# Scratch room in `u` for the DVE-and-DMA transposes of the recurrent input and its gate in the second block

A Trainium2 kernel in raw Bass, reviewed for correctness before it was run.

## The reference

~~~python
import math
import jax, jax.numpy as jnp
from jax import lax
import numpy as np
D_MODEL = 2048
BATCH = 1
SEQ = 256
DEPTH = 2
N_A_LAYERS = DEPTH // 2
N_B_LAYERS = DEPTH - N_A_LAYERS
MEM_LEN = 256
MEM_HEADS = 4
MEM_HEAD_DIM = 128
MEM_WIDTH = MEM_HEADS * MEM_HEAD_DIM
MIX_WIDTH = D_MODEL
POOL_WIDTH = MIX_WIDTH - MEM_WIDTH
POOL_WINDOWS = (2, 4, 8, 16)
N_POOL_GROUPS = len(POOL_WINDOWS)
POOL_GROUP = POOL_WIDTH // N_POOL_GROUPS
DIFF_HEAD_DIM = 64
DIFF_V_DIM = 2 * DIFF_HEAD_DIM
DIFF_HEADS = POOL_WIDTH // DIFF_V_DIM
DIFF_QK_WIDTH = DIFF_HEADS * DIFF_HEAD_DIM
DIFF_V_WIDTH = DIFF_HEADS * DIFF_V_DIM
KV_WIDTH = 2 * DIFF_QK_WIDTH + DIFF_V_WIDTH
ROPE_THETA = 500000.0
ROPE_DIM = DIFF_HEAD_DIM // 4
D_FF = 4 * D_MODEL
Q_BLOCK = 128
EPS = 1e-6
NEG_INF = -1e30
def rms_norm(x, g):
    xf = x.astype(jnp.float32)
    y = xf * lax.rsqrt(jnp.mean(xf * xf, axis=-1, keepdims=True) + EPS)
    return (y * g.astype(jnp.float32)).astype(x.dtype)
def rope_tables(seq):
    pos = jnp.arange(seq, dtype=jnp.float32)
    inv = ROPE_THETA ** (-(jnp.arange(ROPE_DIM // 2, dtype=jnp.float32) * 2.0) / ROPE_DIM)
    ang = pos[:, None] * inv[None, :]
    return jnp.cos(ang), jnp.sin(ang)
def partial_rope(t, cos, sin):
    half = ROPE_DIM // 2
    c = cos[None, :, None, :].astype(t.dtype)
    s = sin[None, :, None, :].astype(t.dtype)
    r1, r2, rest = t[..., :half], t[..., half:ROPE_DIM], t[..., ROPE_DIM:]
    return jnp.concatenate([r1 * c - r2 * s, r1 * s + r2 * c, rest], axis=-1)
def causal_multiscale_pool(u):
    B, S, _ = u.shape
    groups = u.astype(jnp.float32).reshape(B, S, N_POOL_GROUPS, POOL_GROUP)
    csum = jnp.cumsum(groups, axis=1)
    t = jnp.arange(S)
    outs = []
    for g, w in enumerate(POOL_WINDOWS):
        cg = csum[:, :, g]
        lag = jnp.pad(cg, ((0, 0), (w, 0), (0, 0)))[:, :S]
        count = jnp.minimum(t + 1, w).astype(jnp.float32)[None, :, None]
        outs.append((cg - lag) / count)
    mean = jnp.stack(outs, axis=2)
    return (mean - groups).astype(u.dtype)
def memory_cross_attention(q, mem, mem_norm_g, w_mem_kv, mq_g, mk_g):
    B, S, _ = q.shape
    M = mem.shape[1]
    mkv = rms_norm(mem, mem_norm_g) @ w_mem_kv
    k = mkv[..., :MEM_WIDTH].reshape(B, M, MEM_HEADS, MEM_HEAD_DIM)
    v = mkv[..., MEM_WIDTH:].reshape(B, M, MEM_HEADS, MEM_HEAD_DIM)
    q = rms_norm(q.reshape(B, S, MEM_HEADS, MEM_HEAD_DIM), mq_g)
    k = rms_norm(k, mk_g)
    s = jnp.einsum('bqhd,bkhd->bhqk', q, k).astype(jnp.float32) * (MEM_HEAD_DIM ** -0.5)
    p = jax.nn.softmax(s, axis=-1).astype(v.dtype)
    o = jnp.einsum('bhqk,bkhd->bqhd', p, v)
    return o.reshape(B, S, MEM_WIDTH)
def differential_attention(q1, q2, k1, k2, v, lam):
    B, S, H, dk = q1.shape
    dv = v.shape[-1]
    nb = S // Q_BLOCK
    scale = dk ** -0.5
    key_pos = jnp.arange(S)
    def blockify(t):
        return t.reshape(B, nb, Q_BLOCK, H, dk).transpose(1, 0, 2, 3, 4)
    def one_block(args):
        q1b, q2b, start = args
        q_pos = start + jnp.arange(Q_BLOCK)
        mask = key_pos[None, :] <= q_pos[:, None]
        def probs(qb, k):
            s = jnp.einsum('bqhd,bkhd->bhqk', qb, k).astype(jnp.float32) * scale
            return jax.nn.softmax(jnp.where(mask, s, NEG_INF), axis=-1)
        a = probs(q1b, k1) - lam * probs(q2b, k2)
        return jnp.einsum('bhqk,bkhd->bqhd', a.astype(v.dtype), v)
    starts = jnp.arange(nb) * Q_BLOCK
    out = lax.map(one_block, (blockify(q1), blockify(q2), starts))
    return out.transpose(1, 0, 2, 3, 4).reshape(B, S, H, dv)
def shared_kv(x, kv_norm, w_kv, k_norm, cos, sin):
    B, S, _ = x.shape
    kv = rms_norm(x, kv_norm) @ w_kv
    k1 = kv[..., :DIFF_QK_WIDTH].reshape(B, S, DIFF_HEADS, DIFF_HEAD_DIM)
    k2 = kv[..., DIFF_QK_WIDTH:2 * DIFF_QK_WIDTH].reshape(B, S, DIFF_HEADS, DIFF_HEAD_DIM)
    v = kv[..., 2 * DIFF_QK_WIDTH:].reshape(B, S, DIFF_HEADS, DIFF_V_DIM)
    k1 = partial_rope(rms_norm(k1, k_norm), cos, sin)
    k2 = partial_rope(rms_norm(k2, k_norm), cos, sin)
    return k1, k2, v
def squared_relu_mlp(h, w1, w2):
    z = jax.nn.relu(h @ w1)
    return (z * z) @ w2
def first_inputs(seed: int = 0) -> dict:
    key = jax.random.key(seed)
    ks = jax.random.split(key, 20)
    f32 = jnp.float32
    def nrm(k, shape, scale):
        return jax.random.normal(k, shape, f32) * scale
    def gain(k, shape, noise=0.02):
        return 1.0 + noise * jax.random.normal(k, shape, f32)
    return {
        'x': nrm(ks[0], (BATCH, SEQ, D_MODEL), 1.0),
        'mem': nrm(ks[1], (BATCH, MEM_LEN, D_MODEL), 1.0),
        'mix_norm': gain(ks[2], (DEPTH, D_MODEL)),
        'w_in': nrm(ks[3], (DEPTH, D_MODEL, MIX_WIDTH), D_MODEL ** -0.5),
        'w_out': nrm(ks[4], (DEPTH, MIX_WIDTH, D_MODEL), 0.5 * MIX_WIDTH ** -0.5),
        'mem_norm': gain(ks[5], (DEPTH, D_MODEL)),
        'w_mem_kv': nrm(ks[6], (DEPTH, D_MODEL, 2 * MEM_WIDTH), D_MODEL ** -0.5),
        'mem_q_norm': gain(ks[7], (DEPTH, MEM_HEAD_DIM)),
        'mem_k_norm': gain(ks[8], (DEPTH, MEM_HEAD_DIM)),
        'ffn_norm': gain(ks[9], (DEPTH, D_MODEL)),
        'w_ff1': nrm(ks[10], (DEPTH, D_MODEL, D_FF), D_MODEL ** -0.5),
        'w_ff2': nrm(ks[11], (DEPTH, D_FF, D_MODEL), 0.5 * D_FF ** -0.5),
        'pool_w': nrm(ks[12], (N_A_LAYERS, N_POOL_GROUPS, POOL_GROUP, POOL_GROUP), POOL_GROUP ** -0.5),
        'pool_scale': gain(ks[13], (N_A_LAYERS, POOL_WIDTH), 0.1),
        'kv_norm': gain(ks[14], (D_MODEL,)),
        'w_kv': nrm(ks[15], (D_MODEL, KV_WIDTH), D_MODEL ** -0.5),
        'k_norm': gain(ks[16], (DIFF_HEAD_DIM,)),
        'q_norm': gain(ks[17], (N_B_LAYERS, DIFF_HEAD_DIM)),
        'diff_lambda': nrm(ks[18], (N_B_LAYERS, 4, DIFF_HEAD_DIM), 0.1),
        'subln_norm': gain(ks[19], (N_B_LAYERS, DIFF_V_DIM)),
    }
def first_block(x, mem, mix_norm, w_in, w_out, mem_norm, w_mem_kv, mem_q_norm, mem_k_norm,
              ffn_norm, w_ff1, w_ff2, pool_w, pool_scale, kv_norm, w_kv, k_norm, q_norm,
              diff_lambda, subln_norm):
    B, S, _ = x.shape
    cos, sin = rope_tables(S)
    sk1 = sk2 = sv = None
    for i in range(DEPTH):
        if i == N_A_LAYERS:
            sk1, sk2, sv = shared_kv(x, kv_norm, w_kv, k_norm, cos, sin)
        u = rms_norm(x, mix_norm[i]) @ w_in[i]
        if i < N_A_LAYERS:
            a = i
            pooled = causal_multiscale_pool(u[..., :POOL_WIDTH])
            token_out = jnp.einsum('bsgc,gcd->bsgd', pooled, pool_w[a]).reshape(B, S, POOL_WIDTH) * pool_scale[a]
            mem_q = u[..., POOL_WIDTH:]
        else:
            b = i - N_A_LAYERS
            lam_init = 0.8 - 0.6 * math.exp(-0.3 * i)
            q1 = u[..., :DIFF_QK_WIDTH].reshape(B, S, DIFF_HEADS, DIFF_HEAD_DIM)
            q2 = u[..., DIFF_QK_WIDTH:2 * DIFF_QK_WIDTH].reshape(B, S, DIFF_HEADS, DIFF_HEAD_DIM)
            q1 = partial_rope(rms_norm(q1, q_norm[b]), cos, sin)
            q2 = partial_rope(rms_norm(q2, q_norm[b]), cos, sin)
            lq = diff_lambda[b].astype(jnp.float32)
            lam = jnp.exp(jnp.sum(lq[0] * lq[1])) - jnp.exp(jnp.sum(lq[2] * lq[3])) + lam_init
            o = differential_attention(q1, q2, sk1, sk2, sv, lam)
            token_out = (rms_norm(o, subln_norm[b]) * (1.0 - lam_init)).reshape(B, S, DIFF_V_WIDTH)
            mem_q = u[..., 2 * DIFF_QK_WIDTH:]
        mem_out = memory_cross_attention(mem_q, mem, mem_norm[i], w_mem_kv[i], mem_q_norm[i], mem_k_norm[i])
        x = x + jnp.concatenate([token_out, mem_out], axis=-1) @ w_out[i]
        x = x + squared_relu_mlp(rms_norm(x, ffn_norm[i]), w_ff1[i], w_ff2[i])
    return x
DEPTH_2 = 1
LRU_WIDTH = D_MODEL
LRU_BLOCKS = 16
LRU_BLOCK_DIM = LRU_WIDTH // LRU_BLOCKS
LRU_C = 8.0
CONV_WIDTH = 4
CONV_LEFT = 2
N_HEADS = 16
N_KV_HEADS = 4
HEAD_DIM = 128
GROUP = N_HEADS // N_KV_HEADS
ATTN_WIDTH = N_HEADS * HEAD_DIM
KV_WIDTH_2 = N_KV_HEADS * HEAD_DIM
WINDOW = 128
BLOCK = 128
ROT_DIM = HEAD_DIM // 4
NORM_EPS = 1e-6
IN_SPLITS = (LRU_WIDTH, LRU_WIDTH, ATTN_WIDTH, KV_WIDTH_2, KV_WIDTH_2, ATTN_WIDTH, D_MODEL, D_MODEL)
IN_WIDTH = sum(IN_SPLITS)
def rms_norm_2(x, w):
    xf = x.astype(jnp.float32)
    y = xf * lax.rsqrt(jnp.mean(xf * xf, axis=-1, keepdims=True) + NORM_EPS)
    return (y * w.astype(jnp.float32)).astype(x.dtype)
def centred_depthwise_conv(u, w, b):
    s = u.shape[1]
    up = jnp.pad(u, ((0, 0), (CONV_LEFT, CONV_WIDTH - 1 - CONV_LEFT), (0, 0)))
    y = b
    for tap in range(CONV_WIDTH):
        y = y + up[:, tap:tap + s] * w[tap]
    return y
def _linear_combine(e1, e2):
    a1, b1 = e1
    a2, b2 = e2
    return a1 * a2, a2 * b1 + b2
def rg_lru(u, w_r, b_r, w_i, b_i, lam, reverse):
    bsz, s, _ = u.shape
    ub = u.reshape(bsz, s, LRU_BLOCKS, LRU_BLOCK_DIM)
    gate_r = jax.nn.sigmoid(jnp.einsum('bsni,nij->bsnj', ub, w_r).reshape(bsz, s, LRU_WIDTH) + b_r)
    gate_i = jax.nn.sigmoid(jnp.einsum('bsni,nij->bsnj', ub, w_i).reshape(bsz, s, LRU_WIDTH) + b_i)
    log_a = -LRU_C * gate_r.astype(jnp.float32) * jax.nn.softplus(-lam.astype(jnp.float32))
    a = jnp.exp(log_a)
    in_scale = jnp.sqrt(-jnp.expm1(2.0 * log_a))
    b = in_scale * (gate_i * u).astype(jnp.float32)
    _, h = lax.associative_scan(_linear_combine, (a, b), axis=1, reverse=reverse)
    return h
def partial_rope_2(t, cos, sin):
    half = ROT_DIM // 2
    tf = t[..., :ROT_DIM].astype(jnp.float32)
    t1, t2 = tf[..., :half], tf[..., half:]
    c = cos[None, :, None, :]
    sn = sin[None, :, None, :]
    rot = jnp.concatenate([t1 * c - t2 * sn, t2 * c + t1 * sn], axis=-1).astype(t.dtype)
    return jnp.concatenate([rot, t[..., ROT_DIM:]], axis=-1)
def windowed_gqa(q, k, v, sink):
    bsz, s = q.shape[:2]
    nb = s // BLOCK
    qb = q.reshape(bsz, nb, BLOCK, N_KV_HEADS, GROUP, HEAD_DIM)
    def band(t):
        tp = jnp.pad(t, ((0, 0), (BLOCK, BLOCK), (0, 0), (0, 0)))
        tp = tp.reshape(bsz, nb + 2, BLOCK, N_KV_HEADS, HEAD_DIM)
        return jnp.concatenate([tp[:, :-2], tp[:, 1:-1], tp[:, 2:]], axis=2)
    kw, vw = band(k), band(v)
    scores = jnp.einsum('bnqkgd,bnskd->bnkgqs', qb, kw).astype(jnp.float32) * (HEAD_DIM ** -0.5)
    q_idx = jnp.arange(BLOCK)[:, None]
    s_idx = jnp.arange(3 * BLOCK)[None, :]
    band_ok = jnp.abs(s_idx - BLOCK - q_idx) <= WINDOW
    key_pos = (jnp.arange(nb)[:, None] - 1) * BLOCK + jnp.arange(3 * BLOCK)[None, :]
    in_range = (key_pos >= 0) & (key_pos < s)
    mask = band_ok[None] & in_range[:, None, :]
    scores = jnp.where(mask[None, :, None, None], scores, -1e30)
    sink_l = sink.astype(jnp.float32).reshape(1, 1, N_KV_HEADS, GROUP, 1, 1)
    m = jnp.maximum(scores.max(axis=-1, keepdims=True), sink_l)
    e = jnp.exp(scores - m)
    p = e / (e.sum(axis=-1, keepdims=True) + jnp.exp(sink_l - m))
    out = jnp.einsum('bnkgqs,bnskd->bnqkgd', p.astype(v.dtype), vw)
    return out.reshape(bsz, s, ATTN_WIDTH)
def second_inputs(seed: int = 0) -> dict:
    key = jax.random.key(seed)
    ks = jax.random.split(key, 16)
    def nrm(k, shape, fan_in):
        return jax.random.normal(k, shape, jnp.float32) * (fan_in ** -0.5)
    L = DEPTH_2
    x = jax.random.normal(ks[0], (BATCH, SEQ, D_MODEL), jnp.float32)
    norm_pre_w = 1.0 + 0.02 * jax.random.normal(ks[1], (L, D_MODEL), jnp.float32)
    w_in = nrm(ks[2], (L, D_MODEL, IN_WIDTH), D_MODEL)
    conv_w = nrm(ks[3], (L, CONV_WIDTH, LRU_WIDTH), CONV_WIDTH)
    conv_b = 0.01 * jax.random.normal(ks[4], (L, LRU_WIDTH), jnp.float32)
    lru_w_r = nrm(ks[5], (L, 2, LRU_BLOCKS, LRU_BLOCK_DIM, LRU_BLOCK_DIM), LRU_BLOCK_DIM)
    lru_b_r = 0.01 * jax.random.normal(ks[6], (L, 2, LRU_WIDTH), jnp.float32)
    lru_w_i = nrm(ks[7], (L, 2, LRU_BLOCKS, LRU_BLOCK_DIM, LRU_BLOCK_DIM), LRU_BLOCK_DIM)
    lru_b_i = 0.01 * jax.random.normal(ks[8], (L, 2, LRU_WIDTH), jnp.float32)
    a_c = jax.random.uniform(ks[9], (L, 2, LRU_WIDTH), jnp.float32, minval=0.9, maxval=0.999)
    sig = a_c ** (1.0 / LRU_C)
    lru_lambda = jnp.log(sig) - jnp.log1p(-sig)
    attn_sink = jax.random.normal(ks[10], (L, N_HEADS), jnp.float32)
    w_proj_a = nrm(ks[11], (L, LRU_WIDTH, D_MODEL), LRU_WIDTH)
    w_proj_b = nrm(ks[12], (L, ATTN_WIDTH, D_MODEL), ATTN_WIDTH)
    w_out = nrm(ks[13], (L, D_MODEL, D_MODEL), D_MODEL)
    norm_post_w = 1.0 + 0.02 * jax.random.normal(ks[14], (L, D_MODEL), jnp.float32)
    return {'x': x, 'norm_pre_w': norm_pre_w, 'w_in': w_in, 'conv_w': conv_w, 'conv_b': conv_b,
            'lru_w_r': lru_w_r, 'lru_b_r': lru_b_r, 'lru_w_i': lru_w_i, 'lru_b_i': lru_b_i,
            'lru_lambda': lru_lambda, 'attn_sink': attn_sink, 'w_proj_a': w_proj_a,
            'w_proj_b': w_proj_b, 'w_out': w_out, 'norm_post_w': norm_post_w}
def second_block(x, norm_pre_w, w_in, conv_w, conv_b, lru_w_r, lru_b_r, lru_w_i, lru_b_i,
              lru_lambda, attn_sink, w_proj_a, w_proj_b, w_out, norm_post_w):
    bsz, s, _ = x.shape
    pos = jnp.arange(s, dtype=jnp.float32)
    inv_freq = ROPE_THETA ** (-jnp.arange(0, ROT_DIM, 2, dtype=jnp.float32) / ROT_DIM)
    ang = pos[:, None] * inv_freq[None, :]
    cos, sin = jnp.cos(ang), jnp.sin(ang)
    split_at = np.cumsum(IN_SPLITS)[:-1].tolist()
    for l in range(DEPTH_2):
        xn = rms_norm_2(x, norm_pre_w[l])
        z = xn @ w_in[l]
        u_lru, g_lru, q, k, v, g_attn, m_lru, m_attn = jnp.split(z, split_at, axis=-1)
        u = centred_depthwise_conv(u_lru, conv_w[l], conv_b[l])
        h = (rg_lru(u, lru_w_r[l, 0], lru_b_r[l, 0], lru_w_i[l, 0], lru_b_i[l, 0], lru_lambda[l, 0], False)
             + rg_lru(u, lru_w_r[l, 1], lru_b_r[l, 1], lru_w_i[l, 1], lru_b_i[l, 1], lru_lambda[l, 1], True))
        y_a = h.astype(x.dtype) * jax.nn.silu(g_lru)
        q = partial_rope_2(q.reshape(bsz, s, N_HEADS, HEAD_DIM), cos, sin)
        k = partial_rope_2(k.reshape(bsz, s, N_KV_HEADS, HEAD_DIM), cos, sin)
        v = v.reshape(bsz, s, N_KV_HEADS, HEAD_DIM)
        y_b = windowed_gqa(q, k, v, attn_sink[l]) * jax.nn.silu(g_attn)
        merged = (jax.nn.sigmoid(m_lru) * (y_a @ w_proj_a[l])
                  + jax.nn.sigmoid(m_attn) * (y_b @ w_proj_b[l]))
        x = x + rms_norm_2(merged @ w_out[l], norm_post_w[l])
    return x
def setup_inputs(seed=0):
    out = dict(first_inputs(seed))
    for name, value in second_inputs(seed + 1).items():
        if name != "x":
            out[name + "_2"] = value
    return out
def reference(
    x, mem, mix_norm, w_in, w_out, mem_norm, w_mem_kv, mem_q_norm, mem_k_norm, ffn_norm, w_ff1,
    w_ff2, pool_w, pool_scale, kv_norm, w_kv, k_norm, q_norm, diff_lambda, subln_norm,
    norm_pre_w_2, w_in_2, conv_w_2, conv_b_2, lru_w_r_2, lru_b_r_2, lru_w_i_2, lru_b_i_2,
    lru_lambda_2, attn_sink_2, w_proj_a_2, w_proj_b_2, w_out_2, norm_post_w_2,
):
    x = first_block(
        x, mem, mix_norm, w_in, w_out, mem_norm, w_mem_kv, mem_q_norm, mem_k_norm, ffn_norm,
        w_ff1, w_ff2, pool_w, pool_scale, kv_norm, w_kv, k_norm, q_norm, diff_lambda,
        subln_norm,
    )
    return second_block(
        x, norm_pre_w_2, w_in_2, conv_w_2, conv_b_2, lru_w_r_2, lru_b_r_2, lru_w_i_2, lru_b_i_2,
        lru_lambda_2, attn_sink_2, w_proj_a_2, w_proj_b_2, w_out_2, norm_post_w_2,
    )
_drawn_inputs = setup_inputs
def setup_inputs(seed=0):
    import zlib
    import numpy as np
    out = dict(_drawn_inputs(seed))
    spreads = {}
    factors = {'mix_norm': 5.922,
     'mem_norm': 8.0,
     'mem_q_norm': 8.0,
     'mem_k_norm': 8.0,
     'ffn_norm': 3.266,
     'kv_norm': 6.663,
     'k_norm': 8.0,
     'q_norm': 8.0,
     'subln_norm': 63.282,
     'norm_pre_w_2': 10.231,
     'conv_b_2': 16.898,
     'lru_b_r_2': 64.0,
     'lru_b_i_2': 64.0,
     'attn_sink_2': 200.0,
     'norm_post_w_2': 106.059}
    for name, (base, spread) in spreads.items():
        noise = np.random.default_rng([zlib.crc32(name.encode()), seed]).standard_normal(out[name].shape)
        drawn = base * np.exp(spread * noise) if base else spread * noise
        out[name] = __import__('jax').numpy.asarray(drawn.astype(out[name].dtype))
    for name, factor in factors.items():
        out[name] = (out[name] * factor).astype(out[name].dtype)
    return out
~~~

## The kernel before

This version failed with a data race:

~~~text
RaceCondition: Single-core race (core 0)
WRITE(set2_lo_51) without proper synchronization with prior op WRITE(u) which is DVE instruction #1985, but this WRITE is only synchronized with DVE instructions through #1982.
Prior Instruction I-10551 : DVE StreamTranspose wait:S[group_out0]>=54 out=[dt.float32@u_set:[[4096, 128], [64, 4], [256, 4], [1, 32]]] in=[dt.float32@stage_b_set:[[1024, 128], [1, 512]]] 
Current Instruction I-10554 : DVE TensorTensor wait:S[lru_hi]>=1 out=[dt.float32r@set2_lo_51_set:[[4096, 128], [1, 256]]] in=[dt.float32@scan_set:[[512, 128], [1, 256]], dt.float32@set2_hi_50_set:[[4096, 128], [1, 256]]] op=AluOpType.subtract  update:S[lru_lo]++1
~~~

Parts that the change does not touch are left out, as marked.

~~~python
import itertools
import math
from contextlib import ExitStack
import numpy as np
import concourse.bass as bass
from concourse import mybir
P = 128
TOK = 256
TB = TOK // P
D = 2048
NK = D // P
GW = 512
SLAB_K = 2
NSLAB = NK // SLAB_K
SLAB = SLAB_K * GW
RAW = 4
DFF = 4 * D
NCHUNK = DFF // D
MEMW = 512
MH, MD = 4, 128
POOLW = D - MEMW
WINDOWS = (2, 4, 8, 16)
PG = POOLW // len(WINDOWS)
PGT = PG // P
DH, DK, DV = 12, 64, 128
QKW = DH * DK
LAM_INIT = 0.8 - 0.6 * math.exp(-0.3 * 1)
# ... lines 28 to 30 left out
LB = 16
LRU_C = 8.0
EPS = 1e-6
THETA = 500000.0
UTW = TOK + 3
PCOL = {}
# ... lines 37 to 43 left out
NPAR = _at
RKN, RQN, RSINK, RLAM = 0, DK, 2 * DK, 2 * DK + H2
NROW = RLAM + 4 * DK
CID, CCAUS, CBAND = 0, P, P + 3 * P
CR1 = CBAND + 2 * TOK
CR2 = CR1 + 2 * TB * ROPE1
NCON = CR2 + 2 * TB * ROPE2
# ... lines 51 to 74 left out
class Schedule:
# ... lines 76 to 112 left out
    def tail(self, slab_pe, slab_split, source, dst, kt, gain=None, lent=None):
# ... lines 114 to 120 left out
        return t
    def turned(self, slab_turn, slab_split, source, dst, kt, gain=None, room="u0"):
        t, n = self.tails, self.turns
        self.tails += 1
        self.turns += 1
        self.at("dve", slab_turn, "turn", t, source, room)
        self.at("pool", slab_turn, "shuffle", t, n, room)
        self.at("act", slab_split, "tail", t, dst, kt, gain, ("turned", n, room))
        self.at("dve", slab_split, "tail", t, dst, kt, gain, ("turned", n, room))
        return t
    def heads(self, slab_turn, source, room):
        n = self.turns
        self.turns += 1
        self.at("dve", slab_turn, "turn_heads", n, source, room)
        self.at("pool", slab_turn + 2, "shuffle", None, n, room)
        return n
    def grouped(self, j, p):
# ... lines 138 to 166 left out
        self.at("pe", p, "dif_pv", i)
        self.at("act", p + 3, "dif_out", i)
    def norm(self, what, square, slabs):
        parts = {"q": ("sum", "root", "rope"), "k": ("sum", "root", "scale", "rope"), "mq": ("sum", "root")}
        n = self.norms
        self.norms += 1
        self.at("act", square, "norm_square", *what, n)
        for part, s in zip(parts.get(what[0], ("sum", "root", "scale")), slabs, strict=True):
            self.at("dve", s, "norm_" + part, *what, n)
MEMJ, MEM1J = 0, MH // 2
B2J = MEM1J + MH // 2
NJOB = B2J + H2 // 2
NPAIR = DH // 2
def plan():
    sc = Schedule()
    S = NSLAB
    g0 = sc.group("w_mem_kv0", 0, 0, 1)
    g1 = sc.group("w_mem_kv0", 0, GW, 1)
    for g, (a, b) in enumerate(((-1, -1), (-1, 0), (0, 2), (2, 4))):
        sc.tail(a, b, ("mem", g), 1, 4 * g, "mem0")
        sc.groups[g0].need[2 * g] = [("tail_lo", g + 1)]
    for i, s in enumerate((3, 5, 6, 7)):
        sc.at("act", s, "x_stat", 0, i)
    sc.at("dve", 8, "x_rstd", 0)
    sc.epilogue(g0, "memk")
    sc.epilogue(g1, "memv")
    for g, (a, b) in enumerate(((7, 9), (9, 11), (12, 14), (15, 17))):
        sc.tail(a, b, ("x0", g), 0, 4 * g, "mix0")
    for i, s in enumerate((10, 12, 13, 15)):
        sc.at("act", s, "x_stat", 1, i)
    sc.at("dve", 18, "x_rstd", 1)
    q = sc.group("w_in0", 0, POOLW, 0)
    sc.groups[q].need[0] = [("tail_lo", sc.tails - 1)]
    sc.groups[q].need[S - 2] = [("tail_lo", sc.tails)]
    sc.at("dve", S * q + 6, "lambda_sums")
    sc.at("act", S * q + 7, "lambda_exps")
    sc.at("dve", S * q + 8, "lambda_done")
    sc.at("dve", S * (q + 5) + 5, "rope_gains")
    sc.at("dve", S * (q + 6) + 7, "softplus", 0)
    sc.at("dve", S * (q + 7), "softplus", 1)
    us = [sc.group("w_in0", 0, GW * i, 0) for i in range(3)]
    sc.epilogue(q, "store", "u", 1, POOLW)
    for i, g in enumerate(us):
        sc.epilogue(g, "store", "u", 1, GW * i)
    sc.norm(("mk", 0, g0), S * g1 + 2, (S * g1 + 3, S * g1 + 4, S * g1 + 5))
    sc.at("pe", S * q + 3, "mk_tp", 0)
    sc.at("act", S * q + 5, "mk_t", 0)
    sc.norm(("mq", 0, q), S * us[0] + 2, (S * us[0] + 3, S * us[0] + 4))
    sc.attention(MEMJ, S * us[0] + 4)
    sc.attention(MEMJ + 1, S * us[1] + 4)
    out0 = us[2] + 1
    for i, p in enumerate((S * us[2] + 5, S * out0, S * out0 + 2, S * out0 + 4)):
        need = us[(PG * (i + 1) - 1) // GW]
        sc.at("pool", 0, "pool_w", i)
        sc.at("pe", p, "pool_mix", i, need)
        sc.at("act", p + 1, "pool_mid", i)
        sc.at("pe", p + 1, "pool_mm", i)
        sc.at("act", p + 2, "pool_hi", i)
        sc.at("dve", p + 2, "pool_lo", i)
    def project_out(layer, src, dst, rst_ffn, first_order=None, need=(), woven=None):
        gs = [sc.group(f"w_out{layer}", 0, GW * i, src, order=first_order if i == 0 else None) for i in range(4)]
        if woven:
            sc.weave(gs[0], gs[1], woven)
        for n, wanted in need:
            sc.groups[gs[0] + n // S].need[n % S] = [wanted]
        for i, g in enumerate(gs):
            e = sc.end(g)
            sc.epilogue(g, "add", GW * i)
            sc.at("act", e + 1, "x_stat", rst_ffn, i, g)
            sc.tail(e + 3, e + 5, ("x", i, g), dst, 4 * i, f"ffn{layer}")
        sc.at("dve", S * (gs[3] + 1) + 2, "x_rstd", rst_ffn)
    def ffn(layer, rst, a, z, next_rst, next_gain):
        first = sc.group(f"w_ff1{layer}", 0, 0, a)
        sc.groups[first].need[0] = [("tail_lo", sc.tails - 1)]
        sc.groups[first].need[S - 2] = [("tail_lo", sc.tails)]
        sc.loops[first + 1] = dict(layer=layer, tail0=sc.tails, staged0=sc.staged, turn0=sc.turns, rst=rst, a=a, z=z)
        for _ in range(8 * (NCHUNK - 1)):
            sc.group(None, 0, 0, a)
        sc.tails += 4 * (NCHUNK - 1)
        sc.turns += 3 * (NCHUNK - 1)
        sc.staged += 4 * (NCHUNK - 1)
        c = NCHUNK - 1
        prev = len(sc.groups) - 1
        gs = [prev] + [sc.group(f"w_ff1{layer}", 0, D * c + GW * i, a) for i in range(1, 4)]
        for i, g in enumerate(gs):
            sc.epilogue(g, "relu2", rst, sc.staged, sc.tails)
            if i < 3:
                sc.turned(S * (g + 1) + 1, S * (g + 2) + 1, ("staged", sc.staged), z, 4 * i)
            else:
                sc.tail(S * (g + 1) + 3, S * (g + 1) + 5, ("staged", sc.staged), z, 4 * i)
            sc.staged += 1
        fs = []
        for i in range(4):
            g = sc.group(f"w_ff2{layer}", D * c, GW * i, z)
            if i == 0:
                for k, left in ((0, 2), (S - 4, 1), (S - 2, 0)):
                    sc.groups[g].need[k] = [("tail_lo", sc.tails - left)]
            sc.epilogue(g, "add", GW * i)
            sc.at("act", S * (g + 1) + 1, "x_stat", next_rst, i, g)
            fs.append(g)
        for i, g in enumerate(fs):
            sc.tail(S * (g + 1) + 3, S * (g + 1) + 5, ("x", i, g), a, 4 * i, next_gain)
        sc.at("dve", S * (fs[3] + 1) + 2, "x_rstd", next_rst)
    project_out(0, 1, 0, 2, [6, 7, 0, 1, 2, 3, 4, 5],
                [(0, ("att_lo", MEMJ + 2)), (2, ("pool_lo", 1)), (3, ("pool_lo", 2)), (5, ("pool_lo", 3)),
                 (6, ("pool_lo", 4))])
    ffn(0, 2, 0, 1, 3, None)
    def mixed(w, col, fold, pieces=None):
        return sc.group(w, 0, col, 0, pieces=pieces, fold=fold)
    k0 = mixed("w_kv", 0, "kv", True)
    w = S * k0
    q0 = mixed("w_in1", 0, "mix1", True)
    v0 = mixed("w_kv", 2 * QKW, "kv")
    mq = mixed("w_in1", POOLW, "mix1")
    m0 = sc.group("w_mem_kv1", 0, 0, 1)
    m1 = sc.group("w_mem_kv1", 0, GW, 1)
    k1 = mixed("w_kv", 256, "kv", True)
    q1 = mixed("w_in1", 256, "mix1", True)
    k2 = mixed("w_kv", 512, "kv", True)
    q2 = mixed("w_in1", 512, "mix1", True)
    v1 = mixed("w_kv", 2 * QKW + GW, "kv")
    v2 = mixed("w_kv", 2 * QKW + 2 * GW, "kv")
    sc.info.update(mem=(g0, m0), v=(v0, v1, v2), pv=(None, v1, None))
    sc.groups[k0].need[0] = [("tail_lo", sc.tails - 1)]
    sc.groups[k0].need[S - 2] = [("tail_lo", sc.tails)]
    for i in range(4):
        sc.at("pool", w + i, "mem_again", i, sc.tails)
        sc.tail(w + 3 + 5 * i, w + 6 + 5 * i, ("mem1", i), 1, 4 * i, "mem1")
        sc.groups[m0].need[2 * i] = [("tail_lo", sc.tails)]
    sc.info["head_tail"] = sc.tails
    for i, (kg, qg, vg) in enumerate(((k0, q0, v0), (k1, q1, v1), (k2, q2, v2))):
        sc.epilogue(kg, "store2", "kv", 3, 256 * i)
        sc.epilogue(qg, "store2", "u", 3, 256 * i)
        sc.epilogue(vg, "store", "kv", 3, 2 * QKW + GW * i)
    sc.epilogue(mq, "store", "u", 3, POOLW)
    sc.epilogue(m0, "memk")
    sc.epilogue(m1, "memv")
    def slabs(*a):
        return [w + i for i in a]
    sc.norm(("k", 0, k0), w + 9, slabs(10, 11, 12, 13))
    sc.norm(("q", 0, q0), w + 17, slabs(18, 19, 20))
    sc.pair(0, w + 21, w + 22, w + 28)
    sc.pair(1, w + 28, w + 30, w + 36)
    sc.norm(("mq", 1, mq), w + 33, slabs(38, 39))
    sc.norm(("mk", 1, m0), w + 41, slabs(42, 43, 44))
    sc.quad(0, w + 38)
    sc.at("pe", w + 46, "mk_tp", 1)
    sc.at("act", w + 49, "mk_t", 1)
    sc.norm(("sub", 0, None), w + 45, slabs(46, 47, 48))
    sc.roomy(MEM1J, w + 48)
    sc.tail(w + 52, w + 54, ("sub", 0), 1, 0, "subln", lent=m1)
    sc.roomy(MEM1J + 1, w + 58)
    sc.norm(("k", 1, k1), w + 60, slabs(61, 62, 64, 65))
    sc.norm(("q", 1, q1), w + 65, slabs(66, 67, 68))
    sc.pair(2, w + 69, w + 70, w + 76)
    sc.norm(("k", 2, k2), w + 76, slabs(77, 78, 79, 80))
    sc.pair(3, w + 76, w + 78, w + 84)
    sc.norm(("q", 2, q2), w + 83, slabs(85, 86, 87))
    sc.pair(4, w + 87, w + 88, w + 94)
    sc.quad(1, w + 90)
    sc.norm(("sub", 1, None), w + 93, slabs(95, 96, 97))
    sc.pair(5, w + 93, w + 95, w + 101)
    sc.tail(w + 98, w + 102, ("sub", 1), 1, 4, "subln", lent="sd")
    sc.quad(2, w + 102)
    sc.norm(("sub", 2, None), w + 105, slabs(106, 106, 106))
    sc.tail(w + 105, w + 108, ("sub", 2), 1, 8, "subln", lent="sd")
    project_out(1, 1, 0, 4, need=[(0, ("att_lo", B2J)), (4, ("tail_lo", sc.tails - 2)),
                                  (8, ("tail_lo", sc.tails - 1)), (12, ("tail_lo", sc.tails))],
                woven=((6, 7), (0, 1), (2, 3), (4, 5)))
    sc.groups[v2 + 1].need[0].append(("dif_o", 2))
    ffn(1, 4, 0, 1, 5, "pre")
    qs = [sc.group("w_in_2", 0, 2 * D + GW * i, 0) for i in range(4)]
    sc.groups[qs[0]].need[0] = [("tail_lo", sc.tails - 1)]
    sc.groups[qs[0]].need[S - 2] = [("tail_lo", sc.tails)]
    sc.at("pool", S * (qs[0] + 1) + 6, "x_spill", sc.tails)
    for i, g in enumerate(qs):
        sc.epilogue(g, "store", "u", 5, GW * i, late=True)
        sc.at("dve", S * (g + 1) + 4, "rope2", "u", i, g)
        sc.info["queries", i] = sc.heads(S * (g + 1) + 5, ("queries", i), f"q{i}")
    k = sc.group("w_in_2", 0, 3 * D, 0)
    v = sc.group("w_in_2", 0, 3 * D + GW, 0)
    sc.epilogue(k, "store", "k2", 5, 0, late=True)
    sc.epilogue(v, "store", "v2", 5, 0, late=True)
    sc.at("dve", S * (k + 1) + 4, "rope2", "k2", 0, k)
    sc.info["k2"] = k
    sc.info["keys"] = sc.heads(S * (k + 1) + 5, ("keys", 0), "k")
    ga = [sc.group("w_in_2", 0, 3 * D + 2 * GW + GW * i, 0) for i in range(4)]
    for i, g in enumerate(ga):
        sc.epilogue(g, "silu", sc.halves, sc.tails, i, 0, late=True)
        sc.at("pool", S * (g + 1) + 3, "gate_store", i, g)
        sc.halves += 1
    ul = [sc.group("w_in_2", 0, GW * i, 0) for i in range(4)]
    sc.info["ut"] = sc.tails
    for i, g in enumerate(ul):
        sc.epilogue(g, "stage", sc.tails, late=True)
        sc.turned(S * (g + 1) + 4, S * (g + 1) + 12, ("out", g), "ut", 4 * i, room="u0")
    gl = [sc.group("w_in_2", 0, D + GW * i, 0) for i in range(4)]
    for i, g in enumerate(gl):
        sc.epilogue(g, "silu", sc.halves, sc.tails, 4, 0, late=True)
        sc.turned(S * (g + 1) + 4, S * (g + 1) + 12, ("out", g), "gt", 4 * i, room="u0")
        sc.halves += 1
    for j in range(H2 // 2):
        sc.at("pool", S * (ga[1] + j) + 3, "gate_load", j)
        sc.grouped(B2J + j, S * (ga[1] + j) + 4)
    ml = [sc.group("w_in_2", 0, 4 * D + 2 * GW + GW * i, 0) for i in range(8)]
    for i, g in enumerate(ml):
        sc.epilogue(g, "sigm", sc.halves, sc.tails, 4, i, late=True)
        sc.at("pool", S * (g + 1) + 3, "merge_store", i, g)
        sc.halves += 1
    sc.at("dve", S * ul[0] + 2, "lru_const")
    for n in range(LB):
        p = S * gl[2] + 5 * n + 3
        sc.at("pool", p - 8, "lru_w", n)
        sc.at("dve", p - 1, "conv", n)
        sc.at("pe", p, "gates", n)
        sc.at("act", p + 4, "gates", n)
        sc.at("dve", p + 5, "lru_square", n)
        sc.at("act", p + 6, "root", n)
        sc.at("dve", p + 7, "lru", n)
        sc.at("act", p + 8, "lru_hi", n)
        sc.at("dve", p + 9, "lru_lo", n)
    for i in range(4):
        a = sc.group("w_proj_a_2", 0, GW * i, 2)
        b = sc.group("w_proj_b_2", 0, GW * i, 1)
        if i == 0:
            sc.groups[a].need[0] = [("lru_lo", LB - 2)]
            sc.groups[a].need[S - 1] = [("lru_lo", LB)]
            sc.groups[b].need[0] = [("att_lo", NJOB)]
        sc.at("pool", S * a + (4 if i == 0 else 3), "merge_load", i, a)
        sc.epilogue(a, "proj_a", i)
        sc.epilogue(b, "proj_b", sc.tails)
        sc.tail(S * (b + 1) + 3, S * (b + 1) + 5, ("out", b), 0, 4 * i)
    sc.at("pool", S * (b + 1) + 1, "x_back", a)
    for i in range(4):
        g = sc.group("w_out_2", 0, GW * i, 0)
        if i == 0:
            sc.groups[g].need[0] = [("tail_lo", sc.tails - 1)]
            sc.groups[g].need[S - 2] = [("tail_lo", sc.tails)]
        sc.epilogue(g, "last", i)
    return sc
def build(nc, A, out):
    f32, f32r = mybir.dt.float32, mybir.dt.float32r
    ALU, ACT, AX = mybir.AluOpType, mybir.ActivationFunctionType, mybir.AxisListType
    sc = plan()
    S = NSLAB
    GALL = len(sc.groups)
    ctx = ExitStack()
    with ctx:
        place = {}
        def sb(name, cols, dt=f32):
            at = nc.sbuf_base
            place[name] = (at, at + 4 * cols)
            return ctx.enter_context(nc.sbuf_tensor(name, [P, cols], dt))
        def sem(name):
            return ctx.enter_context(nc.semaphore(name))
        raw = sb("raw", RAW * SLAB)
        whi, wlo = sb("whi", RAW * SLAB, f32r), sb("wlo", RAW * SLAB, f32r)
        sets = [(sb("set0_hi", NK * TOK, f32r), sb("set0_lo", NK * TOK, f32r)),
                (sb("set1_hi", NK * TOK, f32r), sb("set1_lo", NK * TOK, f32r))]
        x = sb("x", TB * D)
        u = sb("u", TB * D)
        kv = sb("kv", TB * 2 * POOLW)
        mkv = sb("mkv", 4 * GW)
        stage_a, stage_b = sb("stage_a", TB * GW), sb("stage_b", TB * GW)
        qk = sb("qk", 4 * TOK)
        prob = sb("prob", 4 * TOK)
        ob = sb("ob", 4 * P)
        scan = sb("scan", 2 * TOK)
        const, par, row = sb("const", NCON), sb("par", NPAR), sb("row", NROW)
        small = sb("small", 178)
        rtmp = sb("rtmp", 4 * TB * 2 * MH * ROPE1)
        rgain = sb("rgain", 2 * 4 * TB * ROPE1)
        hgain = sb("hgain", 2)
        rqs = sb("rqs", 3 * 16 + 2 * 8)
        prob_b = nc.alloc_sbuf_tensor_at("prob_b", [P, 4 * TOK], f32, offset=place["ob"][0])
        assert place["scan"][0] == place["ob"][1]
        sets.append(tuple(nc.alloc_sbuf_tensor_at(n, [P, NK * TOK], f32r, offset=at[0])
                          for n, at in (("set2_hi", place["x"]), ("set2_lo", place["u"]))))
        poolm = kv[:, 0:8 * TOK]
        mem = kv[:, 8 * TOK:8 * TOK + TB * D]
        pw = kv[:, 8 * TOK:8 * TOK + 2 * PGT * PG]
        ut = kv[:, 0:LB * UTW]
        lw = kv[:, LB * UTW:LB * UTW + 2 * 4 * P]
        ga = kv[:, LB * UTW + 8 * P:LB * UTW + 8 * P + 4 * P]
        addend = kv[:, LB * UTW + 8 * P:LB * UTW + 8 * P + 2 * TOK]
        w = TB * GW
        rooms = {"u0": (u[:, 0:w], u[:, w:2 * w]), "u1": (u[:, 2 * w:3 * w], u[:, 3 * w:4 * w]),
                 "values": (kv[:, 2 * w:3 * w], kv[:, 5 * w:6 * w]), "kv": (kv[:, 4 * w:5 * w], kv[:, 5 * w:6 * w]),
                 "k": (kv[:, 0:w], mkv[:, 0:w])}
        for i in range(4):
            rooms[f"q{i}"] = kv[:, 0:w], x[:, w * i:w * (i + 1)]
        gt = x
        y = kv[:, 0:TB * D]
        gpost = u[:, 0:D]
        ident = const[:, CID:CID + P]
        SS, RS = 0, 48
        sumsq = [small[:, SS + 8 * k:SS + 8 * k + 8] for k in range(6)]
        rstd = [small[:, RS + 2 * k:RS + 2 * k + 2] for k in range(6)]
        half_rstd = small[:, 60:62]
        nss = small[:, 62:78]
        nrs = small[:, 78:94]
        stats = [[small[:, c:c + 4] for c in cols] for cols in ((94, 98, 102, 110), (162, 166, 170, 174))]
        esink = small[:, 106:110]
        lamv = small[:, 114:118]
        head_gain = small[:, 118:119]
        fin_ss, fin_rs = small[:, 120:128], small[:, 128:130]
        lruc = sb("lruc", 4 * 2 * LB)
        xhs = ob
        acc = [ctx.enter_context(nc.psum_tensor(f"acc{i}", [P, TB * GW], f32)) for i in range(2)]
        tp = ctx.enter_context(nc.psum_tensor("tp", [P, 4 * TOK], f32))
        sd = ctx.enter_context(nc.psum_tensor("sd", [P, 4 * TOK], f32))
        def gain_of(gain, kt):
            c = PCOL.get(gain, 0) + kt
            return head_gain if gain == "subln" else par[:, c:c + 1]
        def causal(t, r):
            return t[:, 2 * TOK * (r // 2) + P * (r % 2):][:, 0:P * (r % 2 + 1)]
        def pair_t(i):
            if i in (0, 2, 4):
                return two(stage_b, 2 * TOK)
            return two(qk, 2 * TOK) if i == 1 else tokens(u, POOLW, GW, D)
        def quad_bank(i):
            lent = sc.info["pv"][i]
            return tp if lent is None else acc[lent % 2]
        pair_score, pair_prob = (tp, sd), (prob, prob_b)
        def tail_bank(lent):
            if isinstance(lent, tuple):
                return rooms[lent[2]][1].rearrange("p (q n t) -> p n q t", q=4, t=32)
            if lent == "sd":
                return sd
            return tp if lent is None else acc[lent % 2]
        def in_blocks(t):
            return t.rearrange("p (n q t) -> p n q t", q=4, t=32)
        def query_scales(j):
            i = 48 + 8 * (j // (MH // 2))
            return rqs[:, i:i + 8].rearrange("p (b h) -> p h b", b=TB)[:, 2 * (j % 2):2 * (j % 2) + 2, :]
        def pair_scales(i, hh):
            q = rqs[:, 16 * (i // 2):16 * (i // 2 + 1)].rearrange("p (b m h) -> p m b h", b=TB, m=2)
            return q[:, :, :, 2 * (i % 2) + hh]
        x_dram = nc.dram_tensor("x_spill", [P, TB * D], f32, kind="Internal").ap()
        ga_dram = nc.dram_tensor("gate_spill", [P, TB * D], f32, kind="Internal").ap()
        mg_dram = nc.dram_tensor("merge_spill", [P, 8 * TB * GW], f32, kind="Internal").ap()
        ld = [sem(f"slab_loaded{i}") for i in range(RAW)]
        w_hi, w_lo, mm = sem("w_hi"), sem("w_lo"), sem("slab_multiplied")
        out_of = [sem("group_out0"), sem("group_out1")]
        names = ("tail_tp", "tail_hi", "tail_lo", "shuffled", "heads_tp", "staged", "x_stat", "rstd_ok", "stage_th",
                 "att_in", "att_qk", "att_score", "att_smx", "att_exp", "att_prob", "att_pt", "att_ptc",
                 "att_pv", "att_o", "att_ot", "att_hi", "att_lo", "dif_in", "dif_qk", "dif_score",
                 "dif_smx", "dif_exp", "dif_prob", "dif_pt", "dif_ptc", "dif_pv", "dif_o",
                 "norm_square", "norm_sum", "rope_gain", "hgain_in",
                 "mk_norm", "mk_tp", "mk_t", "mq_norm", "q_norm", "k_norm", "rope",
                 "pool_mix", "pool_mid", "pool_mm", "pool_hi", "pool_lo",
                 "conv_ok", "gates_pe", "gates_ok", "lru_sq", "lru_root", "lru_ok",
                 "lru_hi", "lru_lo", "lruc_ok", "lexp_ok",
                 "sub_ok", "lamx_ok", "lame_ok", "dve_step", "act_step", "ysq_ok", "fin_ok", "ut_pad",
                 "mem0_in", "mem1_in", "mem2_in", "mem3_in", "x_in", "ident_in",
                 "con_in", "par_in", "row_in", "pm_in", "pw0_in",
                 "pw1_in", "mem2a_in", "mem2b_in",
                 "x_out", "x_again", "ga_out", "ga_in", "mg_out", "mg_in", "lw0_in", "lw1_in", "post_in",
                 "out_done")
        sm = {n: sem(n) for n in names}
        block = ctx.enter_context(nc.Block())
        W = {}
        for i in range(2):
            for n in ("w_in", "w_out", "w_mem_kv", "w_ff1", "w_ff2"):
                W[f"{n}{i}"] = A[n][i]
        W["w_kv"] = A["w_kv"]
        for n in ("w_in_2", "w_proj_a_2", "w_proj_b_2", "w_out_2"):
            W[n] = A[n][0]
        def rows_of(s):
            return [(t, slice((s % RAW) * SLAB + GW * t, (s % RAW) * SLAB + GW * (t + 1))) for t in range(SLAB_K)]
        def tokens(t, lo, n, width):
            return t[:, 0:TB * width].rearrange("p (b n) -> p b n", b=TB)[:, :, lo:lo + n]
        def two(t, n=GW):
            return t[:, 0:TB * n].rearrange("p (b n) -> p b n", b=TB)
        def gout(g):
            g = g if isinstance(g, N) else N(g)
            return out_of[g.base % 2], at(g.half() + 1)
        def headwise(kind, i):
            if kind == "mk":
                return [mkv[:, GW * b:GW * (b + 1)].rearrange("p (h d) -> p h d", d=MD) for b in range(TB)], \
                    MD, None, sm["mk_norm"]
            if kind == "mq":
                return [u[:, D * b + POOLW:D * (b + 1)].rearrange("p (h d) -> p h d", d=MD)
                        for b in range(TB)], MD, None, sm["mq_norm"]
            if kind == "q":
                return [u[:, D * b:D * b + 2 * QKW].rearrange("p (m c) -> p m c", m=2)[:, :, 256 * i:256 * (i + 1)]
                        .rearrange("p m (h d) -> p m h d", d=DK) for b in range(TB)], DK, 0, sm["q_norm"]
            if kind == "k":
                return [kv[:, 2 * POOLW * b:2 * POOLW * b + 2 * QKW]
                        .rearrange("p (m c) -> p m c", m=2)[:, :, 256 * i:256 * (i + 1)]
                        .rearrange("p m (h d) -> p m h d", d=DK) for b in range(TB)], DK, 1, sm["k_norm"]
            return [kv[:, 2 * POOLW * b + 2 * QKW + GW * i:2 * POOLW * b + 2 * QKW + GW * (i + 1)]
                    .rearrange("p (h d) -> p h d", d=DV) for b in range(TB)], DV, None, sm["sub_ok"]
        def squares(t, d, b):
            o = stage_a[:, GW * b:GW * (b + 1)]
# ... lines 562 to 583 left out
        def loop_groups(info, c):
            n = info["layer"]
            L = [(f"w_ff1{n}", N(0), c * D + GW * i, info["a"]) for i in range(1, 4)]
# ... lines 587 to 589 left out
        def ut_tiles(kt, n):
            return ut.rearrange("p (n t) -> p n t", t=UTW)[:, kt:kt + n, 2:2 + TOK]
        def source_ready(eng, src):
            kind = src[0]
# ... lines 594 to 671 left out
        def _(pool):
# ... lines 673 to 731 left out
            def x_back(a):
# ... lines 733 to 735 left out
                dma(gpost, A["post"]).then_inc(sm["post_in"], 16)
            def shuffle(t, n, room):
                blocks, turned = rooms[room]
                if n:
                    pool.wait_ge(sm["shuffled"], 256 * n)
# ... lines 741 to 745 left out
                for q in range(4):
                    for d in range(4):
                        to = turned[32 * d:32 * (d + 1), 256 * q:256 * (q + 1)]
                        of = blocks[32 * q:32 * (q + 1), 256 * d:256 * (d + 1)]
                        if t is None:
                            to = in_blocks(turned[32 * d:32 * (d + 1), :])[:, :, q, :]
                            of = of.rearrange("p (n t) -> p n t", t=32)
                        dma(to, of).then_inc(sm["shuffled"], 16)
# ... lines 754 to 757 left out
            for g, info in list(sc.loops.items()) + [(GALL + 1, None)]:
# ... lines 759 to 761 left out
                if info:
                    for c, k in itertools.product(range(NCHUNK - 1), range(3)):
                        shuffle(4 * c + info["tail0"] + k, 3 * c + info["turn0"] + k, "u0")
        @block.scalar
        def _(act):
            A_ = nc.scalar.activation
# ... lines 768 to 869 left out
            def tail(t, dst, kt, gain, lent=None):
                t = t if isinstance(t, N) else N(t)
                tp = tail_bank(lent)
                if isinstance(lent, tuple) and dst == "gt":
                    act.wait_ge(sm["x_out"], 16)
                if isinstance(lent, tuple):
# ... lines 876 to 878 left out
                if isinstance(lent, tuple):
                    if dst == "ut":
                        for j in range(2):
                            o = ut_tiles(kt + j, 1)[:, 0].rearrange("p (b q t) -> p b q t", b=TB, q=4)
                            ins = A_(o, tp[:, TB * j:TB * (j + 1)], ACT.Copy)
                    elif dst == "gt":
                        ins = A_(in_blocks(gt[:, TOK * kt:TOK * (kt + 2)]), tp[:, 0:2 * TB], ACT.Copy)
                    elif gain is None:
                        ins = A_(in_blocks(sets[dst][0][:, TOK * kt:TOK * (kt + 4)]), tp, ACT.Copy)
                    else:
# ... lines 889 to 892 left out
                        ins = A_(in_blocks(sets[dst][0][:, TOK * kt:TOK * (kt + 4)]), tp, ACT.Copy)
                elif dst == "ut":
                    ins = A_(ut_tiles(kt, 2), tp[:, 0:2 * TOK].rearrange("p (n t) -> p n t", n=2), ACT.Copy)
                elif dst == "gt":
                    act.wait_ge(sm["x_out"], 16)
                    ins = A_(gt[:, TOK * kt:TOK * (kt + 2)], tp[:, 0:2 * TOK], ACT.Copy)
                elif gain is None:
                    ins = A_(sets[dst][0][:, TOK * kt:TOK * (kt + 4)], tp[:], ACT.Copy)
# ... lines 901 to 1020 left out
            for kind, g, info in segments():
# ... lines 1022 to 1025 left out
                else:
                    with act.Fori(0, NCHUNK - 1) as c:
                        cc = N(0, 1, c)
                        for k in range(8):
                            for s in range(S):
# ... lines 1031 to 1033 left out
                                if s == 1 and 1 <= k < 4:
                                    n = cc * 3 + (info["turn0"] + k - 1)
                                    tail(cc * 4 + (info["tail0"] + k - 1), info["z"], 4 * (k - 1), None, ("turned", n, "u0"))
                                if s == 1 and k < 4:
                                    epi_relu2(cc * 8 + (g + k - 1), info["rst"], q, t)
# ... lines 1039 to 1042 left out
        def _(dve):
            V = nc.vector
# ... lines 1045 to 1122 left out
            def tail(t, dst, kt, gain, lent=None):
                t = t if isinstance(t, N) else N(t)
                tp = tail_bank(lent)
                dve.wait_ge(sm["tail_hi"], at(t + 1))
                if isinstance(lent, tuple) and dst == "ut":
                    for j in (2, 3):
                        o = ut_tiles(kt + j, 1)[:, 0].rearrange("p (b q t) -> p b q t", b=TB, q=4)
                        ins = V.tensor_copy(o, tp[:, TB * j:TB * (j + 1)])
                    ins.then_inc(sm["tail_lo"], 1)
                    return
                if isinstance(lent, tuple) and dst == "gt":
                    V.tensor_copy(in_blocks(gt[:, TOK * (kt + 2):TOK * (kt + 4)]), tp[:, 2 * TB:4 * TB])\
                        .then_inc(sm["tail_lo"], 1)
                    return
                if dst == "ut":
                    V.tensor_copy(ut_tiles(kt + 2, 2), tp[:, 2 * TOK:4 * TOK].rearrange("p (n t) -> p n t", n=2))\
                        .then_inc(sm["tail_lo"], 1)
                    return
                if dst == "gt":
                    V.tensor_copy(gt[:, TOK * (kt + 2):TOK * (kt + 4)], tp[:, 2 * TOK:4 * TOK])\
                        .then_inc(sm["tail_lo"], 1)
                    return
# ... lines 1145 to 1157 left out
                ins.then_inc(sm["tail_lo"], 1)
            def turn(t, source, room):
                source_ready(dve, source)
                for b in range(TB):
                    o = rooms[room][0].rearrange("p (d m b t) -> p b m d t", d=4, m=4, b=TB)[:, b]
                    ins = V.transpose(o, source_rows(source, b).rearrange("p (m d t) -> p m d t", m=4, d=4))
                ins.then_inc(sm["tail_tp"], 1)
            def turn_heads(n, source, room):
                if n > sc.info["queries", 0]:
                    dve.wait_ge(sm["shuffled"], 256 * n)
                kind, i = source
                dve.wait_ge(sm["rope"], 5 if kind == "keys" else i + 1)
                for b in range(TB):
                    rows = mkv[:, GW * b:GW * (b + 1)] if kind == "keys" else u[:, D * b + GW * i:D * b + GW * (i + 1)]
                    o = rooms[room][0].rearrange("p (d m b t) -> p b m d t", d=4, m=4, b=TB)[:, b]
                    ins = V.transpose(o, rows.rearrange("p (m d t) -> p m d t", m=4, d=4))
                ins.then_inc(sm["heads_tp"], 1)
# ... lines 1175 to 1354 left out
            def lru_const():
                pad = ut.rearrange("p (n t) -> p n t", t=UTW)
                V.memset(pad[:, :, 0:2], 0.0)
                V.memset(pad[:, :, UTW - 1:UTW], 0.0).then_inc(sm["ut_pad"], 1)
            def conv(n):
                dve.wait_ge(sm["tail_hi"], at(sc.info["ut"] + n // 4 + 1))
                dve.wait_ge(sm["tail_lo"], sc.info["ut"] + n // 4 + 1)
                dve.wait_ge(sm["ut_pad"], 1)
                if n >= 2:
# ... lines 1364 to 1367 left out
                pc = PCOL["convw"] + 4 * n
                link(V.tensor_scalar(xh, ut[:, base:base + TOK], par[:, pc:pc + 1],
                                     par[:, PCOL["convb"] + n:PCOL["convb"] + n + 1], ALU.mult, ALU.add))
                for k in range(1, 4):
                    ins = V.scalar_tensor_tensor(out=xh, in0=ut[:, base + k:base + k + TOK],
                                                 scalar=par[:, pc + k:pc + k + 1], in1=xh,
                                                 op0=ALU.mult, op1=ALU.add)
# ... lines 1375 to 1391 left out
            def lru(n):
# ... lines 1393 to 1397 left out
                link(V.tensor_tensor(scan[:, 0:TOK], scan[:, 0:TOK], scan[:, TOK:2 * TOK], ALU.add))
                V.tensor_tensor(scan[:, 0:TOK], scan[:, 0:TOK], gt[:, TOK * n:TOK * (n + 1)], ALU.mult)\
                    .then_inc(sm["lru_ok"], 1)
            def lru_lo(n):
# ... lines 1402 to 1476 left out
            for kind, g, info in segments():
# ... lines 1478 to 1481 left out
                else:
                    with dve.Fori(0, NCHUNK - 1) as c:
                        cc = N(0, 1, c)
                        for k in range(8):
                            for s in range(S):
# ... lines 1487 to 1489 left out
                                if s == 1 and 1 <= k < 4:
                                    tail(cc * 4 + (info["tail0"] + k - 1), info["z"], 4 * (k - 1), None, ("turned", None, "u0"))
                                if s == 1 and k < 4:
                                    epi_relu2(cc * 8 + (g + k - 1), info["rst"], q, t)
                                if s == 1 and k < 3:
                                    turn(t, ("staged", q), "u0")
                                if s == 5 and k == 3:
                                    tail(t, info["z"], 4 * k, None)
# ... lines 1498 to 1511 left out
        def _(pe):
            T = nc.tensor
# ... lines 1514 to 1747 left out
def packed(inputs):
# ... lines 1749 to 1764 left out
    return np.ascontiguousarray(par), np.tile(row[None, :], (P, 1))
def kernel(**inputs):
# ... lines 1767 to 1774 left out
    arrays.update(const=const, poolm=poolm, par=par, row=row,
                  post=np.tile(inputs["norm_post_w_2"][0][None, :], (P, 1)))
    nc = bacc.Bacc("TRN2", target_bir_lowering=False, num_devices=1)
    args, sent = {}, {}
    for n, a in arrays.items():
        sent["in_" + n] = np.ascontiguousarray(a)
        args[n] = nc.dram_tensor("in_" + n, a.shape, mybir.dt.from_np(a.dtype), kind="ExternalInput").ap()
    out = nc.dram_tensor("out", (1, TOK, D), mybir.dt.float32, kind="ExternalOutput").ap()
# ... lines 1783 to 1785 left out
~~~

## The change

The second block transposes the LRU input (`ut`) and the gate (`gt`) without TensorE: DVE transposes 32×32 blocks, sixteen DMAs move the blocks across partitions, and ACT and DVE copy the result out. Both steps need scratch space in `u`, whose columns later become `set2_lo`, the low half of the LRU output. The change moves that scratch from the first half of `u` to the second, so that early `lru_lo` tiles and late gate transposes use different columns.

~~~diff
--- before.py
+++ after.py
@@ -358,13 +358,13 @@
     ul = [sc.group("w_in_2", 0, GW * i, 0) for i in range(4)]
     sc.info["ut"] = sc.tails
     for i, g in enumerate(ul):
         sc.epilogue(g, "stage", sc.tails, late=True)
-        sc.turned(S * (g + 1) + 4, S * (g + 1) + 12, ("out", g), "ut", 4 * i, room="u0")
+        sc.turned(S * (g + 1) + 4, S * (g + 1) + 12, ("out", g), "ut", 4 * i, room="u1")
     gl = [sc.group("w_in_2", 0, D + GW * i, 0) for i in range(4)]
     for i, g in enumerate(gl):
         sc.epilogue(g, "silu", sc.halves, sc.tails, 4, 0, late=True)
-        sc.turned(S * (g + 1) + 4, S * (g + 1) + 12, ("out", g), "gt", 4 * i, room="u0")
+        sc.turned(S * (g + 1) + 4, S * (g + 1) + 12, ("out", g), "gt", 4 * i, room="u1")
         sc.halves += 1
     for j in range(H2 // 2):
         sc.at("pool", S * (ga[1] + j) + 3, "gate_load", j)
         sc.grouped(B2J + j, S * (ga[1] + j) + 4)
~~~

## The check

The check is the build for the chip, then a run in the instruction-level simulator with its race detector on. The run must end, and the outputs must be finite and agree with the reference within bounds. The ways it can end:

A. it passes
B. a data race: two accesses to the same memory (SBUF, PSUM or DRAM) that nothing orders, a PSUM bank conflict among them
C. a semaphore race: a wait that different increments can meet, or an increment or clear that is not ordered with a wait and can change what the wait sees
D. deadlock or hang: instructions wait on each other for ever, whether the build finds the cycle, the simulator stops, or the run times out
E. NaN or inf turns up in an output or on the way
F. wrong values: finite, but they differ from the reference by more than the check allows
G. a read of memory that was never written or still holds another tile's data, or an access out of bounds
H. the build refuses the kernel: no space, an operand or instruction that the hardware rules do not allow, or a check of the builder such as low-precision accumulation
I. the chip stops the program with an error

## The review, before the run

**The reported overlap.** `set2_lo` is allocated at `place["u"]`, so `lru_lo` n writes `u[:, 256n:256n+256]`. With `p = S * gl[2] + 5 * n + 3` and `S = 8`, `lru_lo` 0 runs at slab `S*gl[2]+12`. The turn of `gl[2]` runs at `S*(gl[2]+1)+4`, the same slab, and used to write `u[:, 0:1024]`. That is the race in the message, and it would also have spoiled values.

**New room against `set2_lo`.** `u1` is `u[:, 2048:3072]` for blocks and `u[:, 3072:4096]` for turned data, which are tiles 8 to 15.
- The last turn (`gl[3]`) is at `S*gl[2]+20` and its tail at `S*gl[2]+28`.
- `lru_lo` 8 is at `S*gl[2]+52` and `lru_lo` 12 at `S*gl[2]+72`, so the margin is 24 slabs.
- Tiles 0 to 7 share no column with `u1`.

**Is that margin backed by semaphores?** Pool must wait for the turn before reading its blocks; that wait is in the omitted lines 741–745, but `turn` does increment `tail_tp`. ACT's tail should wait for `shuffled` (omitted, 876–878). The DVE tail waits `dve.wait_ge(sm["tail_hi"], at(t + 1))`. This chain covers the turn's writes, the DMA reads and writes, and ACT's reads, all before any later DVE write. DVE's own tail read precedes `lru` n, whose `lru_ok` leads through `lru_hi` back to `lru_lo`.

**Room reuse between groups.** The turn of group i+1 falls in the same slab as the tail of group i (`S*(g+1)+12` equals `S*(g+2)+4`). `turned` for i is called first, so the tail comes first if jobs in a slab keep insertion order. The message agrees: the turn is DVE #1985 and the `lru_lo`, planned after it, follows. Shuffle i+1 needs the new turn, which follows DVE's read of the old turned data. This was the same with `u0`, and that run got as far as the turn of `gl[2]`.

**First use of `u1`.** It holds the second token block of the queries, stored with `"store", "u", 5`. `turn_heads` reads both blocks, and its `heads_tp` increment is on the b=1 transpose. The keys' `turn_heads` waits `shuffled` at `256 * n`, after all four query shuffles. The keys are turned well before the first `ul` turn, so the queries in `u` are dead. No call in `plan()` used `"u1"` before. The FFN loops stay on `u0` and end earlier.

**Later users of `u`.** `gpost = u[:, 0:D]` is loaded by `x_back`, scheduled after the last projections, and does not touch the room in its transpose phase.

**Layout.** `turned[32d+i, (q, m, b, t)]` holds feature 32d+i of tile m at token 128b+32q+t. `tail_bank` views it as `p n q t` with n = 2m+b. The `ut` copies take `tp[:, TB*j:TB*(j+1)]` as (b, q, t), and the `gt` copies take n 0–3 and 4–7. Shapes match, and both rooms are 1024 wide.

**Counts.** Each shuffle adds 16 × 16 = 256. `tail_tp`, `tail_hi` and `tail_lo` still rise once per tail. Nothing visible depends on the room's name, so no wait changes.

**`gt` over queries in `x`.** Job 7 starts at `S*gl[0]+4`; `gl[3]` overwrites queries 3 at `S*gl[2]+28`. `lru_hi` n overwrites tile n only after `lru` n has read it.

**Rest of the pipeline.** `lru_lo` 13 is at slab 77 from `gl[2]`, before `w_proj_a_2` starts at slab 80. `lru_lo` 15 is at slab 87, the slab of `need[S - 1]`. Its inputs come from PE at slab 78, so no cycle appears. Numerics are unchanged: the path only moves fp32.

**Least trusted.** The stretch after `lru_lo` 0 had not been reached with this transpose path. Omitted code could also use the second half of `u` as scratch.

Chances: A 82%, B 8%, C 1%, D 2%, E 1%, F 4%, G 1%, H 1%, I 0%.

Forecast: A.

## The result

The version passed the check. It also gave the right result on a Trainium2 chip.

## Why

**The overlap that stopped the earlier version.** `set2_lo` is allocated at `place["u"]`, and `lru_lo` n writes 256 columns from column 256n. With `p = S * gl[2] + 5 * n + 3` and S = 8, `lru_lo` 0 is at slab `S*gl[2]+12`. The turn of `gl[2]`, at `S * (g + 1) + 4`, is in that same slab and wrote into `u[:, 0:1024]`. The race message names this pair: a `StreamTranspose` into `u`, then a write of `set2_lo` that was "only synchronized with DVE instructions through #1982".

The turn of `gl[3]`, at +20, would also have overwritten the finished tiles 0 and 1, written at +12 and +17. That follows from the numbers; it was not run past the race.

**Why the new room is clear.** `u1` is columns 2048–3071 for the blocks and 3072–4095 for the turned data, which are tiles 8–11 and 12–15. The last turn is at +20 and its tail at +28. `lru_lo` 8 is at +52 and `lru_lo` 12 at +72. Tiles 0–7 share no column with the room.

**What orders the accesses.** Slabs give only the order of the code; semaphores give the ordering.
- The turn raises `tail_tp`, each batch of shuffle DMAs raises `shuffled` by 16 × 16 = 256, and the DVE tail has `dve.wait_ge(sm["tail_hi"], at(t + 1))`. The Pool and ACT waits in between are not printed.
- DVE's own read of the turned half comes before `lru_ok`, and `lru_lo` waits on `lru_hi`, as the message shows.

**Reuse between groups.** The tail of group i and the turn of group i+1 share a slab. With the tail first, DVE has already waited for ACT, hence for the DMAs, before it overwrites the blocks. The reverse order would let the turn overwrite blocks that DMAs still read. The code of `at` is left out, but this is the same order as under `u0`. The earlier run got as far as the turn of `gl[2]` without a complaint about it, and the passing run covers the rest.

**The former contents of `u1`.** This half held the second token block of the queries. `turn_heads` reads it in its b = 1 transpose, the one that carries `heads_tp`. The keys' turn waits with `dve.wait_ge(sm["shuffled"], 256 * n)`, which counts all four query shuffles. The first `ul` turn comes later.

**Nearby variants (none of them run).**
- Moving only the `ul` call would leave the reported race, because the offending turn belongs to `gl`.
- Moving only the `gl` call would also clear the reported overlap: the last `ul` tail is at `S*gl[2]-4`, before `lru_lo` 0.
- With a step of one slab per LRU block instead of five, `lru_lo` 8 would land at +20, the slab of the last turn, so the margin in the second half would be gone. `lru` 8, at +18, would then also stand before the tail of `gl[2]` at +20, which brings its gate tile.

**Not settled.** The runs do not show how much slack the margin of 24 slabs gives in time, nor which of the omitted waits is indispensable.

## On a chip

This version gave the right result on a Trainium2 chip, so for that run nothing stayed open; a simulator pass alone does not show how the sixteen shuffle DMAs finish on silicon. The Trainium skill's page "DMA: Bandwidth & Descriptors" says that only the full semaphore count proves that the data has landed. The printed `pool.wait_ge(sm["shuffled"], 256 * n)` makes each new batch wait for the full count of all earlier ones; the waits that guard the reads of a batch are among the omitted lines.

## The review in hindsight

The review was right. The deciding step was to place both sides on one scale: the last tail at `S*gl[2]+28` against `lru_lo` 8 at +52 and `lru_lo` 12 at +72, with the columns of `u1` counted as tiles 8 to 15. It did not rest on slabs alone but went on to ask "Is that margin backed by semaphores?" and followed `tail_tp`, `shuffled` and `tail_hi` back to DVE, marking the waits it could not see.

It also checked the other end of the room's life, the queries of the second token block that lived there earlier. That is where a move to another scratch area could have traded one race for another. Its remark that the room's reuse between groups "was the same with `u0`" used the earlier run as evidence correctly: the detector had accepted that pattern up to the turn of `gl[2]`. No real flaw shows.

## What to carry to other kernels

When scratch shares memory with a buffer that fills gradually, work out which tile of that buffer each scratch column is, and compare the last scratch use with the first write of that tile. When scratch moves, check both ends of its new place: who used those bytes last before, and who takes them next. Then find the semaphore chain behind the order, also between two instructions of the same engine: in the failed run the detector refused two DVE writes that nothing but program order separated.
